# A change to a kernel

A Trainium2 kernel in raw Bass. Each change is traced through the code before it is run; then its result is given, and at the end why.

## The inputs

From the reference program:

~~~python
D_MODEL = 1024
BATCH = 1
SEQ = 256
DEPTH = 2
GRID_W = 64
CTX_LEN = 256
N_MIXERS = 2
Q_BLOCK = 128
NORM_EPS = 1e-6
ROPE_THETA = 10000.0
N_MOD = 6
MLA_HEADS = 8
MLA_Q_RANK = 384
MLA_KV_RANK = 256
MLA_NOPE_DIM = 128
MLA_ROPE_DIM = 64
MLA_V_DIM = 128
GQA_HEADS = 8
GQA_KV_HEADS = 2
GQA_GROUP = GQA_HEADS // GQA_KV_HEADS
GQA_HEAD_DIM = 128
PEER_HEADS = 8
PEER_N_KEYS = 128
PEER_N_EXPERTS = PEER_N_KEYS * PEER_N_KEYS
PEER_KEY_DIM = 256
PEER_HALF_DIM = PEER_KEY_DIM // 2
PEER_TOPK = 16
PEER_CHUNK = 128
kernel_name = 'hybrid_mla_gqa_peer_dit'
_drawn_inputs = setup_inputs
def setup_inputs(seed: int = 0) -> dict:
    key = jax.random.key(seed)
    ks = jax.random.split(key, 64)
    counter = [0]
    def nrm(shape, scale):
        k = ks[counter[0]]
        counter[0] += 1
        return jax.random.normal(k, shape, jnp.float32) * scale
    def gain(n):
        return 1.0 + nrm((n,), 0.02)
    d = D_MODEL
    inp = {
        'x': nrm((BATCH, SEQ, d), 1.0),
        'c': nrm((BATCH, d), 1.0),
        'ctx': nrm((BATCH, CTX_LEN, d), 1.0),
        'c_ctx': nrm((d,), 1.0),
    }
    for i in range(DEPTH):
        pre = 'l%d_' % i
        inp[pre + 'ada_w'] = nrm((d, N_MOD * d), 0.5 * d ** -0.5)
        inp[pre + 'ada_b'] = nrm((N_MOD * d,), 0.01)
        inp[pre + 'norm_mix'] = gain(d)
        inp[pre + 'norm_ffn'] = gain(d)
        if i % N_MIXERS == 0:
            inp[pre + 'mla_w_in'] = nrm((d, MLA_Q_RANK + MLA_KV_RANK + MLA_ROPE_DIM), d ** -0.5)
            inp[pre + 'mla_q_norm'] = gain(MLA_Q_RANK)
            inp[pre + 'mla_w_uq'] = nrm((MLA_Q_RANK, MLA_HEADS * (MLA_NOPE_DIM + MLA_ROPE_DIM)), MLA_Q_RANK ** -0.5)
            inp[pre + 'mla_kv_norm'] = gain(MLA_KV_RANK)
            inp[pre + 'mla_w_ukv'] = nrm((MLA_KV_RANK, MLA_HEADS * (MLA_NOPE_DIM + MLA_V_DIM)), MLA_KV_RANK ** -0.5)
            inp[pre + 'mla_w_o'] = nrm((MLA_HEADS * MLA_V_DIM, d), (MLA_HEADS * MLA_V_DIM) ** -0.5)
        else:
            inp[pre + 'gqa_w_qkv'] = nrm((d, (GQA_HEADS + 2 * GQA_KV_HEADS) * GQA_HEAD_DIM), d ** -0.5)
            inp[pre + 'gqa_q_norm'] = gain(GQA_HEAD_DIM)
            inp[pre + 'gqa_k_norm'] = gain(GQA_HEAD_DIM)
            inp[pre + 'gqa_w_o'] = nrm((GQA_HEADS * GQA_HEAD_DIM, d), (GQA_HEADS * GQA_HEAD_DIM) ** -0.5)
        inp[pre + 'peer_w_query'] = nrm((d, PEER_HEADS * PEER_KEY_DIM), d ** -0.5)
        inp[pre + 'peer_k1'] = nrm((PEER_HEADS, PEER_N_KEYS, PEER_HALF_DIM), PEER_HALF_DIM ** -0.5)
        inp[pre + 'peer_k2'] = nrm((PEER_HEADS, PEER_N_KEYS, PEER_HALF_DIM), PEER_HALF_DIM ** -0.5)
        inp[pre + 'peer_u'] = nrm((PEER_N_EXPERTS, d), d ** -0.5)
        inp[pre + 'peer_v'] = nrm((PEER_N_EXPERTS, d), 1.0)
    inp['norm_out'] = gain(d)
    return inp
def setup_inputs(seed=0):
    import zlib
    import numpy as np
    out = dict(_drawn_inputs(seed))
    spreads = {}
    factors = {'l0_norm_mix': 4.983,
     'l0_mla_q_norm': 7.521,
     'l0_mla_kv_norm': 4.278,
     'l1_ada_b': 2.704,
     'l1_norm_mix': 8.0,
     'l1_gqa_q_norm': 8.0,
     'l1_gqa_k_norm': 8.0,
     'norm_out': 7.697,
     'l1_norm_ffn': 6.757}
    for name, (base, spread) in spreads.items():
        noise = np.random.default_rng([zlib.crc32(name.encode()), seed]).standard_normal(out[name].shape)
        drawn = base * np.exp(spread * noise) if base else spread * noise
        out[name] = __import__('jax').numpy.asarray(drawn.astype(out[name].dtype))
    for name, factor in factors.items():
        out[name] = (out[name] * factor).astype(out[name].dtype)
    return out
~~~

## The kernel

This version passes the check below. Parts that the changes do not touch are left out, as marked.

~~~python
import math
from contextlib import ExitStack
import numpy as np
import concourse.bass as bass
from concourse import mybir
F32, BF16, U32, I32 = mybir.dt.float32, mybir.dt.bfloat16, mybir.dt.uint32, mybir.dt.int32
ALU = mybir.AluOpType
ACT = mybir.ActivationFunctionType
AX = mybir.AxisListType
P = 128
D = 1024
KD = D // P
CTX, SEQ = 256, 256
TOK = CTX + SEQ
NC = TOK // P
CC = CTX // P
EPS = 1e-6
H = 8
NOPE, ROPE = 128, 64
QR, KVR = 384, 256
KQ, KKV = QR // P, KVR // P
HALF = 384
GKV = 2
NKEY = 128
TOPK = 16
MODW = 6 * D
LAYERS = 2
SH_A, SC_A, G_A, SH_F, SC_F, G_F = range(6)
LAT, CON = 0, 1
NEG = -3.0e38
# ... lines 31 to 38 stand in the diff
    def built(self, *args, **more):
        self.phase_sems = []
        build(self, *args, **more)
        self.nc.clear_and_free_semaphores(self.phase_sems)
        self.nc.all_engine_barrier()
    return built
class Kernel:
    def __init__(self, nc, dram, out):
        self.nc, self.dram, self.out = nc, dram, out
        self.names = 0
    def sem(self, name):
        self.names += 1
        handle = self.nc.alloc_semaphore(name=f"{name}_{self.names}")
        self.phase_sems.append(handle)
        return handle
    def lasting_sem(self, name):
        self.names += 1
        return self.ctx.enter_context(self.nc.semaphore(f"{name}_{self.names}"))
    def view(self, region, at, *shape, dtype=None):
        n = int(np.prod(shape))
        v = region[:, at:at + n]
        if dtype is not None:
            v = v.bitcast(dtype)
        if len(shape) == 2:
            v = v.rearrange("p (a b) -> p a b", a=shape[0])
        if len(shape) == 3:
            v = v.rearrange("p (a b c) -> p a b c", a=shape[0], b=shape[1])
        return v
    def build(self):
        nc = self.nc
        with ExitStack() as ctx:
# ... lines 70 to 72 left out
            self.x = sb("x", [P, NC, D])
            self.h = sb("h", [P, NC * D])
            self.hT = self.view(sb("hT", [P, KD * TOK]), 0, KD, TOK)
            self.arena = sb("arena", [P, RING * 2 * D])
            self.aux = sb("aux", [P, 7296])
            self.small = sb("small", [P, 384 + P])
            self.bank = [ctx.enter_context(nc.psum_tensor(f"bank{i}", [P, 512], F32)) for i in range(8)]
            self.loaded_x = self.lasting_sem("loaded_x")
            self.adaln()
# ... lines 82 to 155 stand in the diff
        bc = v(self.arena, 0, 4, D)
        hT = self.hT
        junk = v(self.aux, 0, D)
        ssq, var, std, rstd = (v(self.small, 64 + 4 * i, NC) for i in range(4))
        sem = self.sem
        bc_loaded, sq_done, mean_done, sqrt_done, rstd_done = (sem(n) for n in ("bc_loaded", "sq_done", "mean_done", "sqrt_done", "rstd_done"))
        scaled, h_ready, t_done, t_copied = sem("scaled"), sem("h_ready"), sem("t_done"), sem("t_copied")
        first, n = chunks[0], len(chunks)
        base = layer * MODW
# ... lines 165 to 170 stand in the diff
                        sp.dma_start(bc[:, 2 * kd + j, :], src.broadcast_to([P, D])).then_inc(bc_loaded, 16)
                if prefetch:
                    prefetch(sp)
            @block.scalar
            def _(act):
                act.wait_ge(self.loaded_x, 32)
                for i, c in enumerate(chunks):
                    if i:
                        act.wait_ge(sq_done, i)
                    nc.scalar.activation(junk, self.x[:, c, :], ACT.Square, accum_out=ssq[:, c:c + 1]).then_inc(sq_done, 1)
                act.wait_ge(mean_done, 1)
                nc.scalar.activation(std[:, first:], var[:, first:], ACT.Sqrt).then_inc(sqrt_done, 1)
                for i, c in enumerate(chunks):
                    for q in range(2):
                        act.wait_ge(t_done, 2 * i + q + 1)
                        nc.scalar.copy(hT[:, 4 * q:4 * q + 4, c * P:(c + 1) * P],
                                       self.bank[(2 * i + q) % 8][:].rearrange("p (a b) -> p a b", a=4)).then_inc(t_copied, 1)
            @block.vector
            def _(dve):
                dve.wait_ge(sq_done, n)
                nc.vector.tensor_scalar(var[:, first:], ssq[:, first:], 1.0 / D, EPS, ALU.mult, ALU.add).then_inc(mean_done, 1)
                dve.wait_ge(sqrt_done, 1)
                nc.vector.reciprocal(rstd[:, first:], std[:, first:]).then_inc(rstd_done, 1)
                dve.wait_ge(rstd_done, 1)
                dve.wait_ge(bc_loaded, 64)
                for i, c in enumerate(chunks):
                    hc = self.h[:, c * D:(c + 1) * D]
                    nc.vector.scalar_tensor_tensor(out=hc, in0=self.x[:, c, :], scalar=rstd[:, c:c + 1], in1=bc[:, 2 * kind(c), :],
                                                   op0=ALU.mult, op1=ALU.mult).then_inc(scaled, 1)
                    dve.wait_ge(scaled, i + 1)
                    nc.vector.tensor_tensor(hc, hc, bc[:, 2 * kind(c) + 1, :], ALU.add).then_inc(h_ready, 1)
            @block.tensor
            def _(pe):
                pe.wait_ge(self.loaded_x, 32)
                for i, c in enumerate(chunks):
                    pe.wait_ge(h_ready, i + 1)
                    for q in range(2):
                        for k in range(4):
                            kk = 4 * q + k
                            last = nc.tensor.transpose(self.bank[(2 * i + q) % 8][:, k * P:(k + 1) * P],
                                                       self.h[:, c * D + kk * P:c * D + (kk + 1) * P], self.ident[:])
                        last.then_inc(t_done, 1)
# ... lines 213 to 219 left out
        self.rope_cols = v(self.arena, 7168, TOK)
# ... lines 221 to 231 left out
    def mla_in(self):
        nc, v, sem = self.nc, self.view, self.sem
        hT, rr = self.hT, self.rope_rows
        cT = self.cT = v(self.arena, 8192, 6, TOK)
# ... lines 236 to 241 left out
        an_ready, kr_step, bank_free, t_done, t_copied = (sem(n) for n in ("an_ready", "kr_step", "bank_free", "t_done", "t_copied"))
        with nc.Block() as block:
            @block.tensor
            def _(pe):
                pe.wait_ge(self.w_in_loaded, 48)
                def project(c):
                    for half in range(2):
                        if c >= 2:
                            pe.wait_ge(bank_free, c - 1)
                        for k in range(KD):
                            last = nc.tensor.matmul(self.bank[2 * (c % 2) + half][:, 0:HALF], hT[:, k, c * P:(c + 1) * P],
                                                    self.w_in[:, k, half * HALF:(half + 1) * HALF], start=(k == 0), stop=(k == KD - 1))
                        last.then_inc(a_done, 1)
                def transposes(c):
# ... lines 256 to 258 left out
                    for j in range(6):
                        last = nc.tensor.transpose(self.bank[4 + j // 3][:, (j % 3) * P:(j % 3 + 1) * P], an[:, c % 2, j * P:(j + 1) * P], self.ident[:])
# ... lines 261 to 268 left out
            def _(act):
                for c in range(NC):
                    act.wait_ge(a_done, 2 * c + 2)
                    b = self.bank[2 * (c % 2)], self.bank[2 * (c % 2) + 1]
                    if c:
                        act.wait_ge(sq_done, 2 * c)
                    nc.scalar.activation(junk[:, 0:QR], b[0][:, 0:QR], ACT.Square, accum_out=ssq[:, c, 0:1]).then_inc(sq_done, 1)
                    nc.scalar.activation(junk[:, QR:QR + KVR], b[1][:, 0:KVR], ACT.Square, accum_out=ssq[:, c, 1:2]).then_inc(sq_done, 1)
                    act.wait_ge(mean_done, 2 * c + 2)
                    nc.scalar.activation(std[:, c, :], var[:, c, :], ACT.Sqrt).then_inc(sqrt_done, 1)
                    act.wait_ge(rstd_done, c + 1)
                    if c >= 2:
                        act.wait_ge(t_done, 2 * (c - 1))
                    nc.scalar.mul(an[:, c % 2, 0:QR], b[0][:, 0:QR], rstd[:, c, 0:1]).then_inc(an_ready_a, 1)
                    nc.scalar.mul(an[:, c % 2, QR:QR + KVR], b[1][:, 0:KVR], rstd[:, c, 1:2]).then_inc(an_ready_a, 1)
            @block.vector
            def _(dve):
                step = 0
                for c in range(NC):
                    b1 = self.bank[2 * (c % 2) + 1]
                    dve.wait_ge(sq_done, 2 * c + 2)
                    for j, width in enumerate((QR, KVR)):
                        nc.vector.tensor_scalar(var[:, c, j:j + 1], ssq[:, c, j:j + 1], 1.0 / width, EPS, ALU.mult, ALU.add).then_inc(mean_done, 1)
# ... lines 292 to 295 left out
                    dst = an[:, c % 2, QR + KVR:QR + KVR + ROPE]
                    nc.vector.tensor_tensor(kr[:, 0, 0:ROPE], b1[:, KVR:KVR + ROPE], rr[:, c, 0:ROPE], ALU.mult).then_inc(kr_step, 1)
                    nc.vector.tensor_tensor(kr[:, 1, 0:ROPE], b1[:, KVR + ROPE:KVR + 2 * ROPE], rr[:, c, ROPE:2 * ROPE], ALU.mult).then_inc(kr_step, 1)
                    dve.wait_ge(kr_step, step + 2)
                    nc.vector.tensor_tensor(dst, kr[:, 0, 0:ROPE], kr[:, 1, 0:ROPE], ALU.add).then_inc(kr_step, 1)
                    dve.wait_ge(kr_step, step + 3)
                    nc.vector.tensor_copy(an[:, c % 2, QR + KVR + ROPE:2 * HALF], dst).then_inc(kr_step, 1)
# ... lines 303 to 305 left out
                    dve.wait_ge(an_ready_a, 2 * c + 2)
                    dve.wait_ge(kr_step, step)
                    dve.sem_inc(an_ready, 1)
                    dve.sem_inc(bank_free, 1)
                    for j in range(6):
                        dve.wait_ge(t_done, 2 * c + j // 3 + 1)
                        src, dst = self.bank[4 + j // 3][:, (j % 3) * P:(j % 3 + 1) * P], cT[:, j, c * P:(c + 1) * P]
                        if j < 5:
# ... lines 314 to 320 stand in the diff
        OT = self.hT
# ... lines 322 to 328 stand in the diff
        S_BANK, T_BANK, O_BANK = (3, 4), (5, 6), 7
        lo, hi = chunks[0] * P, (chunks[-1] + 1) * P
        with nc.Block() as block:
            @block.sync
            def _(sp):
# ... lines 334 to 351 stand in the diff
                    for i, (q, k) in enumerate(terms):
                        last = nc.tensor.matmul(self.bank[S_BANK[u % 2]][:, 0:keys_of(c)], q, k, start=(i == 0), stop=(i == len(terms) - 1))
                    last.then_inc(s_done, 1)
                def transposes(u):
                    c = units[u][1]
                    pe.wait_ge(p_ready, u + 1)
                    if u >= 2:
                        pe.wait_ge(pt_copied, u - 1)
                    for t in range(keys_of(c) // P):
                        last = nc.tensor.transpose(self.bank[T_BANK[u % 2]][:, t * P:(t + 1) * P], probs[:, u % 2, t * P:(t + 1) * P], self.ident[:])
                    last.then_inc(pt_done, 1)
                def values(u):
                    hd, c = units[u]
                    pe.wait_ge(pt_copied, u + 1)
                    if u % nch == 0 and hd:
                        pe.wait_ge(o_copied, hd)
                    n = keys_of(c) // P
                    for t in range(n):
                        last = nc.tensor.matmul(self.bank[O_BANK][:, c * P:(c + 1) * P], v_rows(hd, t), pT[:, u % 2, t * P:(t + 1) * P],
                                                start=(t == 0), stop=(t == n - 1))
                    last.then_inc(pv_done, 1)
                if head_proj:
                    proj(0)
                for u in range(U + 2):
                    if u < U:
                        scores(u)
                        if head_proj and u % nch == 1 and units[u][0] + 1 < H:
                            proj(units[u][0] + 1)
                    if 1 <= u <= U:
# ... lines 381 to 386 stand in the diff
                    pre("act", act)
                def exps(u):
                    c = units[u][1]
                    act.wait_ge(mx_done, u + 1)
                    if u >= 2:
                        act.wait_ge(pt_done, u - 1)
                    nc.scalar.activation(probs[:, u % 2, 0:keys_of(c)], self.bank[S_BANK[u % 2]][:, 0:keys_of(c)], ACT.Exp,
                                         bias=nbias[:, u:u + 1], scale=scale, accum_out=rsum[:, u:u + 1]).then_inc(exp_done, 1)
                def copy_pt(u):
                    c = units[u][1]
                    act.wait_ge(pt_done, u + 1)
                    if u >= 2:
# ... lines 399 to 410 stand in the diff
            def _(dve):
                if pre:
                    pre("dve", dve)
                def maxima(u):
                    c = units[u][1]
                    dve.wait_ge(s_done, u + 1)
                    nc.vector.tensor_reduce(nmax[:, u:u + 1], self.bank[S_BANK[u % 2]][:, 0:keys_of(c)], AX.X, ALU.max, negate=True).then_inc(mx, 1)
                    dve.wait_ge(mx, u + 1)
                    nc.vector.tensor_scalar(nbias[:, u:u + 1], nmax[:, u:u + 1], scale, None, ALU.mult).then_inc(mx_done, 1)
                def normalise(u):
                    c = units[u][1]
                    dve.wait_ge(exp_done, u + 1)
                    nc.vector.reciprocal(rinv[:, u:u + 1], rsum[:, u:u + 1]).then_inc(rinv_done, 1)
                    dve.wait_ge(rinv_done, u + 1)
                    pr = probs[:, u % 2, 0:keys_of(c)]
                    nc.vector.tensor_scalar(pr, pr, rinv[:, u:u + 1], None, ALU.mult).then_inc(p_ready, 1)
                def copy_out(hd):
# ... lines 428 to 443 stand in the diff
    def mla_attention(self):
        nc, v = self.nc, self.view
        cT = self.cT
# ... lines 447 to 452 stand in the diff
            if who == "pe":
                eng.wait_ge(self.w_up_loaded, 64)
                for c in range(NC):
                    for n in range(2):
                        for k in range(KKV):
                            last = nc.tensor.matmul(self.bank[2 * c + n][:], cT[:, KQ + k, c * P:(c + 1) * P], self.w_uv[:, k, n * 512:(n + 1) * 512],
                                                    start=(k == 0), stop=(k == KKV - 1))
                        last.then_inc(v_done, 1)
                eng.wait_ge(v_copied, 8)
            if who == "act":
                for i in range(0, 8, 2):
                    eng.wait_ge(v_done, i + 1)
                    nc.scalar.copy(V[:, i // 2, 0:512], self.bank[i][:]).then_inc(v_copied, 1)
            if who == "dve":
# ... lines 467 to 497 stand in the diff
        self.keys = v(self.aux, 3072, NKEY)
        self.diag = v(self.aux, 3712, 2 * GRP, P)
        self.first = [(self.wq, self.keys), (v(self.aux, 3712, KD, P), v(self.small, 384, NKEY))]
        if layer == 1:
            for side in range(2):
                self.first.append((v(self.h, side * KD * P, KD, P), self.x[:, 0, side * NKEY:(side + 1) * NKEY]))
        self.first_loaded = self.lasting_sem("first_loaded")
        for j, (wq, keys) in enumerate(self.first):
            sp.dma_start(wq, self.w_query_rows(layer, j)).then_inc(self.first_loaded, 16)
            sp.dma_start(keys, self.key_rows(layer, j)).then_inc(self.first_loaded, 16)
    @phase
    def peer(self, layer, chunks):
        nc, v, sem = self.nc, self.view, self.sem
# ... lines 511 to 514 left out
        ring = v(self.arena, 0, RING, 2 * D)
        scores = v(self.aux, 0, 2, NC, 2 * NKEY)
# ... lines 517 to 536 left out
        before = 2 * GRP * 2 * D
# ... lines 538 to 555 left out
        Q_BANK, S_BANK = self.bank[4], self.bank[5]
# ... lines 557 to 559 left out
        def job_of(i, it):
            hd, c = place[i]
# ... lines 562 to 572 left out
        with nc.Block() as block:
            @block.sync
            def _(sp):
# ... lines 576 to 579 left out
                for kd in kinds:
                    seg = layer * MODW + G_F * D
# ... lines 582 to 595 left out
            def _(pool):
                nc.gpsimd.iota(iota_i, pattern=[[1, TOPK]], base=0, channel_multiplier=0).then_inc(iota_done, 1)
                with pool.Fori(0, H // 2) as it:
                    for i in range(body):
                        pool.wait_ge(idx_ready, it * body + i + 1)
                        pool.sem_inc(token, 1)
                        for g in range(NG):
                            pool.wait_ge(slots_free, it * (body * NG) + i * NG + g + 1)
                            pool.sem_inc(token, 1)
                            for k in range(g * GRP, (g + 1) * GRP):
                                nc.gpsimd.indirect_dma_start(
                                    out=ring[:, k, :], out_offset=None, in_=table,
                                    in_offset=bass.IndirectOffsetOnAxis(ap=idx[:, i % 2, k:k + 1], axis=0)).then_inc(gathered[k], 16)
# ... lines 609 to 870 left out
    def gqa_in(self):
        nc, v, sem = self.nc, self.view, self.sem
        NQK = H + GKV
        V = self.gV = v(self.arena, 0, NC, GKV * P)
# ... lines 875 to 881 left out
        a_done, sq_done, chain, mean_done, sqrt_done, bank_free, r_ready, t_done, t_copied, v_copied = (
# ... lines 883 to 885 left out
        def src(c, j):
# ... lines 887 to 890 left out
        with nc.Block() as block:
            @block.tensor
            def _(pe):
                pe.wait_ge(self.w_qkv_loaded, 48)
                def project(c):
                    if c >= 2:
                        pe.wait_ge(bank_free, c - 1)
                    for n in ((0, 1, 2) if c >= CC else (2,)):
                        for k in range(KD):
                            last = nc.tensor.matmul(self.bank[3 * (c % 2) + n][:], self.hT[:, k, c * P:(c + 1) * P], self.w_qkv[:, k, n * 512:(n + 1) * 512],
                                                    start=(k == 0), stop=(k == KD - 1))
                    last.then_inc(a_done, 1)
                def transposes(c):
                    pe.wait_ge(r_ready, c + 1)
                    groups = ([list(range(0, 4)), list(range(4, 8))] if c >= CC else []) + [[8, 9]]
                    for i, g in enumerate(groups):
# ... lines 907 to 909 left out
                        for jj, j in enumerate(g):
                            last = nc.tensor.transpose(self.bank[6 + n % 2][:, jj * P:(jj + 1) * P], n3[:, j, :], self.ident[:])
# ... lines 912 to 918 left out
            def _(act):
                for c in range(NC):
                    act.wait_ge(a_done, c + 1)
                    if c:
                        act.wait_ge(sq_done, sq_before[c])
                    for j in heads(c):
                        nc.scalar.activation(junk[:, j, :], src(c, j), ACT.Square, accum_out=ssq[:, c, j:j + 1]).then_inc(sq_done, 1)
                    nc.scalar.copy(V[:, c, :], self.bank[3 * (c % 2) + 2][:, GKV * P:2 * GKV * P]).then_inc(v_copied, 1)
                    act.wait_ge(mean_done, c + 1)
                    j0 = heads(c)[0]
                    nc.scalar.activation(std[:, c, j0:], var[:, c, j0:], ACT.Sqrt).then_inc(sqrt_done, 1)
            @block.vector
            def _(dve):
# ... lines 932 to 936 left out
                for c in range(NC):
# ... lines 938 to 940 left out
                    nc.vector.tensor_scalar(var[:, c, j0:], ssq[:, c, j0:], 1.0 / P, EPS, ALU.mult, ALU.add).then_inc(mean_done, 1)
# ... lines 942 to 949 left out
                    dve.sem_inc(bank_free, 1)
# ... lines 951 to 962 left out
                    link(nc.vector.tensor_tensor(n3[:, hs, :], n3[:, hs, :], n2[:, hs, :], ALU.add))
                    dve.sem_inc(r_ready, 1)
                    cols = slice(c * P, (c + 1) * P)
                    groups = ([(qT, 0, 4), (qT, 4, 4)] if c >= CC else []) + [(kT, 0, 2)]
                    for i, (dst, at, m) in enumerate(groups):
                        n = t_before[c] + i
                        dve.wait_ge(t_done, n + 1)
                        nc.vector.tensor_copy(dst[:, at:at + m, cols], self.bank[6 + n % 2][:, 0:m * P].rearrange("p (a b) -> p a b", b=P)).then_inc(t_copied, 1)
# ... lines 971 to 977 stand in the diff
        every = list(range(NC))
        if i == 0:
            self.norm(0, SH_A, SC_A, every, self.mla_weights)
            self.mla_in()
            self.mla_attention()
            ffn = every
        else:
            self.norm(1, SH_A, SC_A, every, self.gqa_weights)
# ... lines 986 to 990 left out
    def finish(self):
        nc, v, sem = self.nc, self.view, self.sem
# ... lines 993 to 995 left out
        g_loaded, sq_done, mean_done, sqrt_done, rstd_done, o_ready, stored = (
            sem(n) for n in ("g_loaded", "sq_done", "mean_done", "sqrt_done", "rstd_done", "o_ready", "stored"))
        with nc.Block() as block:
            @block.sync
            def _(sp):
                sp.dma_start(gain, self.dram["norm_out"].broadcast_to([P, D])).then_inc(g_loaded, 16)
                for i in range(2):
                    sp.wait_ge(o_ready, i + 1)
                    sp.dma_start(self.out[0, i * P:(i + 1) * P, :], self.h[:, i * D:(i + 1) * D]).then_inc(stored, 16)
                sp.wait_ge(stored, 32)
            @block.scalar
            def _(act):
                for i in range(2):
                    if i:
                        act.wait_ge(sq_done, i)
                    nc.scalar.activation(junk, self.x[:, CC + i, :], ACT.Square, accum_out=ssq[:, i:i + 1]).then_inc(sq_done, 1)
                act.wait_ge(mean_done, 1)
                nc.scalar.activation(std, var, ACT.Sqrt).then_inc(sqrt_done, 1)
            @block.vector
            def _(dve):
                dve.wait_ge(sq_done, 2)
                nc.vector.tensor_scalar(var, ssq, 1.0 / D, EPS, ALU.mult, ALU.add).then_inc(mean_done, 1)
                dve.wait_ge(sqrt_done, 1)
                nc.vector.reciprocal(rstd, std).then_inc(rstd_done, 1)
                dve.wait_ge(rstd_done, 1)
                dve.wait_ge(g_loaded, 16)
                for i in range(2):
                    nc.vector.scalar_tensor_tensor(out=self.h[:, i * D:(i + 1) * D], in0=self.x[:, CC + i, :], scalar=rstd[:, i:i + 1], in1=gain,
                                                   op0=ALU.mult, op1=ALU.mult).then_inc(o_ready, 1)
def rope_tables(rot):
    rows = SEQ // 64
# ... lines 1027 to 1035 left out
def kernel(**inputs):
# ... lines 1037 to 1039 left out
    def tiles(w):
# ... lines 1041 to 1044 left out
    def ahead(w):
        return np.concatenate([w, w[0:4]])
    cos, sin = rope_tables(ROPE)
    gcos, gsin = rope_tables(P)
    w_in = g["l0_mla_w_in"]
    uq = g["l0_mla_w_uq"].reshape(QR, H, NOPE + ROPE)
    uqr = uq[:, :, NOPE:]
    ukv = g["l0_mla_w_ukv"].reshape(KVR, H, 256)
    arrays = {
# ... lines 1054 to 1062 stand in the diff
        "gcol": np.concatenate([g["l0_mla_q_norm"].reshape(KQ, P), g["l0_mla_kv_norm"].reshape(KKV, P)]).T,
        "w_uq": tiles(np.concatenate([uq, swap(uqr, ROPE // 4)], axis=2).reshape(QR, H * 256)),
        "w_uk": tiles(ukv[:, :, :P].reshape(KVR, H * P)),
        "w_uv": tiles(ukv[:, :, P:].reshape(KVR, H * P)),
        "w_o0": tiles(g["l0_mla_w_o"]),
        "w_o1": tiles(g["l1_gqa_w_o"]),
        "w_qkv": tiles(g["l1_gqa_w_qkv"]),
        "rope_g": np.concatenate([gcos, gsin], axis=1).reshape(NC, P, 2 * P).transpose(1, 0, 2),
        "gain_g": np.concatenate([g["l1_gqa_q_norm"], g["l1_gqa_k_norm"]])[None],
# ... lines 1072 to 1079 left out
    dram = {k: nc.dram_tensor(f"in_{k}", a.shape, mybir.dt.from_np(a.dtype), kind="ExternalInput").ap() for k, a in arrays.items()}
# ... lines 1081 to 1085 left out
~~~

## The check

Each version is built for the chip and then run in the instruction-level simulator with its race detector on. The run must end, and the outputs must be finite and agree with the reference within bounds. A version can fail by a data race, a semaphore race, a deadlock, NaN or inf, wrong values, a read of memory that it has not written, or a refusal by the build. The simulator fills memory that was never written with NaN and refuses most reads of bytes that still belong to an earlier tile.

## Change 1, to the kernel above

~~~diff
--- before.py
+++ after.py
@@ -31,8 +31,10 @@
 GRP = 4
 NG = TOPK // GRP
 RING = TOPK
-ADA_SLOTS = 4
-ADA_CHUNK = 512
+Q = 32
+NQ = P // Q
+ADA = NQ * 512
+ADA_ROUNDS = MODW // ADA
 def kind(c):
     return CON if c < CC else LAT
 def phase(build):
@@ -82,74 +84,90 @@
             self.layer(0)
             self.layer(1)
             self.finish()
+    def ada_places(self, layer, rows_at, gains_at):
+        self.rows = self.view(rows_at[0], rows_at[1], ADA_ROUNDS, 512)
+        self.gains = gains_at[0][:, gains_at[1]:gains_at[1] + 512]
+        self.ada_rows_loaded = self.sem("ada_rows_loaded")
+        self.ada_sum, self.ada_added, self.ada_done = self.sem("ada_sum"), self.sem("ada_added"), self.sem("ada_done")
+        self.mod_stored[layer] = self.lasting_sem("mod_stored")
+    def ada_load_rows(self, layer, eng):
+        bias = self.dram["ada_b"][layer:layer + 1, :].rearrange("o (i s n) -> s o i n", s=NQ, n=512)
+        for s in range(NQ):
+            eng.dma_start(self.rows[s * Q:(s + 1) * Q], bias[s].broadcast_to([Q, ADA_ROUNDS, 512])).then_inc(self.ada_rows_loaded, 16)
+            eng.dma_start(self.gains[s * Q:(s + 1) * Q], self.dram["gains"][layer, s:s + 1, :].broadcast_to([Q, 512])).then_inc(self.ada_rows_loaded, 16)
+    def ada_store(self, layer, eng):
+        eng.wait_ge(self.ada_done, 5)
+        dst = self.modd[:, layer * MODW:(layer + 1) * MODW].rearrange("k (i s n) -> s k i n", s=NQ, n=512)
+        for s in range(NQ):
+            eng.dma_start(dst[s], self.rows[s * Q:s * Q + 2]).then_inc(self.mod_stored[layer], 16)
+    def ada_products(self, bank, k, weights):
+        for s in range(NQ):
+            last = self.nc.tensor.matmul(bank[s * Q:(s + 1) * Q, :], self.cs[:, k, :], weights[:, s * 512:(s + 1) * 512],
+                                         start=(k == 0), stop=(k == KD - 1))
+        return last
+    def ada_add(self, bank, i):
+        r = self.rows[:, i, :]
+        return self.nc.vector.tensor_tensor(r, r, bank[:], ALU.add)
+    def ada_scales(self, dve):
+        for i, seg in ((0, SC_A), (2, SC_F)):
+            first = seg * D // 512 - i * NQ
+            r = self.rows[first * Q:(first + 2) * Q, i, :]
+            self.nc.vector.scalar_tensor_tensor(out=r, in0=r, scalar=1.0, in1=self.gains[first * Q:(first + 2) * Q, :],
+                                                op0=ALU.add, op1=ALU.mult).then_inc(self.ada_done, 1)
+        dve.sem_inc(self.ada_done, 3)
+    def ada_weights(self, layer, i, k):
+        return self.dram["ada"][layer, bass.ds(i * KD + k, 1), :, :].rearrange("a p n -> p (a n)")
     @phase
     def adaln(self):
         nc, d, v = self.nc, self.dram, self.view
-        slots = v(self.arena, 0, ADA_SLOTS, KD * ADA_CHUNK)
-        rows = self.arena[0:2, 16384:16384 + LAYERS * MODW]
-        bias = self.aux[0:2, 0:MODW]
-        gains = self.h[0:2, 0:2 * LAYERS * D]
-        cols, cs = v(self.small, 0, KD, 2), v(self.small, 16, KD, 2)
+        slots = v(self.arena, 0, KD, ADA)
+        self.cs = v(self.aux, 7040, KD, Q)
+        cols = v(self.small, 0, KD, 2)
         sem = self.sem
-        loaded_c, loaded_bias, silu_done = sem("loaded_c"), sem("loaded_bias"), sem("silu_done")
-        w_loaded = [sem(f"w_loaded{s}") for s in range(ADA_SLOTS)]
-        w_free, mm_done, bank_free, dve, stored = sem("w_free"), sem("mm_done"), sem("bank_free"), sem("dve_step"), sem("stored")
-        bias_used, bias1_loaded = sem("bias_used"), sem("bias1_loaded")
-        per_layer = MODW // ADA_CHUNK
-        rounds = per_layer // ADA_SLOTS
+        loaded_c, silu_done, cs_zero = sem("loaded_c"), sem("silu_done"), sem("cs_zero")
+        w_loaded = [sem(f"w_loaded{k}") for k in range(KD)]
+        w_free, bank_free = sem("w_free"), sem("bank_free")
         self.modd = nc.dram_tensor("mod_rows", (2, LAYERS * MODW), F32, kind="Internal").ap()
+        self.mod_stored = [None] * LAYERS
+        self.ada_places(0, (self.aux, 0), (self.aux, 1536))
+        bank = self.bank[0]
         with nc.Block() as block:
             @block.sync
             def _(sp):
-                sp.dma_start(cols, d["c_cols"]).then_inc(loaded_c, 16)
-                with sp.Fori(0, LAYERS * rounds) as it:
-                    for s in range(ADA_SLOTS):
-                        sp.wait_ge(w_free, it * ADA_SLOTS + s + 1)
-                        sp.dma_start(slots[:, s, :], d["ada"][bass.ds(it * ADA_SLOTS + s, 1), :, :].rearrange("a p n -> p (a n)")).then_inc(w_loaded[s], 16)
-                sp.wait_ge(dve, 4)
-                sp.dma_start(self.modd, rows).then_inc(stored, 16)
-                sp.wait_ge(stored, 16)
+                with sp.Fori(0, ADA_ROUNDS) as it:
+                    for k in range(KD):
+                        sp.wait_ge(w_free, it * KD + k + 1)
+                        sp.dma_start(slots[:, k, :], self.ada_weights(0, it, k)).then_inc(w_loaded[k], 16)
+                self.ada_store(0, sp)
+                sp.wait_ge(self.mod_stored[0], 16 * NQ)
             @block.scalar
             def _(act):
-                act.dma_start(bias, d["ada_b"][0]).then_inc(loaded_bias, 16)
-                act.dma_start(gains, d["gains"]).then_inc(loaded_bias, 16)
+                act.dma_start(cols, d["c_cols"]).then_inc(loaded_c, 16)
+                self.ada_load_rows(0, act)
                 act.dma_start(self.ident[:], d["ident"]).then_inc(self.loaded_x, 16)
                 act.dma_start(self.x[:], d["tokens"]).then_inc(self.loaded_x, 16)
                 act.wait_ge(loaded_c, 16)
-                nc.scalar.activation(cs, cols, ACT.Silu).then_inc(silu_done, 1)
-                act.wait_ge(bias_used, per_layer)
-                act.dma_start(bias, d["ada_b"][1]).then_inc(bias1_loaded, 16)
+                act.wait_ge(cs_zero, 1)
+                nc.scalar.activation(self.cs[:, :, 0:2], cols, ACT.Silu).then_inc(silu_done, 1)
             @block.tensor
             def _(pe):
+                pe.sem_inc(w_free, KD)
                 pe.wait_ge(silu_done, 1)
-                pe.sem_inc(w_free, ADA_SLOTS)
-                with pe.Fori(0, LAYERS * rounds) as it:
-                    for s in range(ADA_SLOTS):
-                        pe.wait_ge(w_loaded[s], it * 16 + 16)
-                        pe.wait_ge(bank_free, it * ADA_SLOTS + s + 1)
-                        for k in range(KD):
-                            last = nc.tensor.matmul(self.bank[s][0:2, :], cs[:, k, :], slots[:, s, k * ADA_CHUNK:(k + 1) * ADA_CHUNK],
-                                                    start=(k == 0), stop=(k == KD - 1))
-                        last.then_inc(mm_done, 1)
+                with pe.Fori(0, ADA_ROUNDS) as it:
+                    pe.wait_ge(bank_free, it + 1)
+                    for k in range(KD):
+                        pe.wait_ge(w_loaded[k], it * 16 + 16)
+                        self.ada_products(bank, k, slots[:, k, :]).then_inc(w_free, 1)
             @block.vector
-            def _(dve_e):
-                dve_e.sem_inc(bank_free, ADA_SLOTS)
-                for layer in range(LAYERS):
-                    dve_e.wait_ge(loaded_bias if layer == 0 else bias1_loaded, 32 if layer == 0 else 16)
-                    with dve_e.Fori(0, rounds) as it:
-                        for s in range(ADA_SLOTS):
-                            dve_e.wait_ge(mm_done, it * ADA_SLOTS + layer * per_layer + s + 1)
-                            nc.vector.tensor_tensor(rows[:, bass.ds(it * (ADA_SLOTS * ADA_CHUNK) + layer * MODW + s * ADA_CHUNK, ADA_CHUNK)],
-                                                    self.bank[s][0:2, :],
-                                                    bias[:, bass.ds(it * (ADA_SLOTS * ADA_CHUNK) + s * ADA_CHUNK, ADA_CHUNK)],
-                                                    ALU.add).then_inc(bank_free, 1)
-                            dve_e.sem_inc(w_free, 1)
-                    dve_e.wait_ge(bank_free, ADA_SLOTS + (layer + 1) * per_layer)
-                    dve_e.sem_inc(bias_used, per_layer)
-                    for n, seg in enumerate((SC_A, SC_F)):
-                        r = rows[:, layer * MODW + seg * D:layer * MODW + (seg + 1) * D]
-                        g = gains[:, (2 * layer + n) * D:(2 * layer + n + 1) * D]
-                        nc.vector.scalar_tensor_tensor(out=r, in0=r, scalar=1.0, in1=g, op0=ALU.add, op1=ALU.mult).then_inc(dve, 1)
+            def _(dve):
+                nc.vector.memset(self.cs, 0.0).then_inc(cs_zero, 1)
+                dve.sem_inc(bank_free, 1)
+                dve.wait_ge(self.ada_rows_loaded, 32 * NQ)
+                for i in range(ADA_ROUNDS):
+                    dve.wait_ge(w_free, (i + 2) * KD)
+                    self.ada_add(bank, i).then_inc(bank_free, 1)
+                dve.wait_ge(bank_free, 1 + ADA_ROUNDS)
+                self.ada_scales(dve)
     @phase
     def norm(self, layer, seg_sh, seg_sc, chunks, prefetch=None):
         nc, v = self.nc, self.view
@@ -165,6 +183,7 @@
         with nc.Block() as block:
             @block.sync
             def _(sp):
+                sp.wait_ge(self.mod_stored[layer], 16 * NQ)
                 for kd in (LAT, CON):
                     for j, seg in enumerate((seg_sc, seg_sh)):
                         src = self.modd[kd:kd + 1, base + seg * D:base + (seg + 1) * D]
@@ -314,7 +333,7 @@
                             nc.vector.tensor_scalar(dst, src, self.gcol[:, j:j + 1], None, ALU.mult).then_inc(t_copied, 1)
                         else:
                             nc.vector.tensor_copy(dst, src).then_inc(t_copied, 1)
-    def attention(self, layer, chunks, keys_of, v_rows, v_tiles_of, score_terms, scale, head_proj=None, pre=None):
+    def attention(self, layer, chunks, keys_of, v_rows, score_terms, scale, head_proj=None, pre=None, between=None):
         nc, v, sem = self.nc, self.view, self.sem
         probs = v(self.aux, 0, 2, TOK)
         pT = v(self.aux, 1024, 2, TOK)
@@ -322,7 +341,7 @@
         nmax, nbias, rsum, rinv = (v(self.small, 128 + 32 * i, 32) for i in range(4))
         s_done, mx, mx_done, exp_done, rinv_done, p_ready, pt_done, pt_copied, pv_done, o_done, o_copied = (
             sem(n) for n in ("s_done", "mx", "mx_done", "exp_done", "rinv_done", "p_ready", "pt_done", "pt_copied", "pv_done", "o_done", "o_copied"))
-        proj_done, proj_copied = sem("proj_done"), sem("proj_copied")
+        proj_done = sem("proj_done")
         nch = len(chunks)
         units = [(hd, c) for hd in range(H) for c in chunks]
         U = len(units)
@@ -334,18 +353,18 @@
                 if pre:
                     pre("sp", sp)
                 self.first_queries(layer, sp)
+                if between:
+                    between("sp", sp, 0)
             @block.tensor
             def _(pe):
                 if pre:
                     pre("pe", pe)
                 def proj(hd):
-                    if hd:
-                        pe.wait_ge(proj_copied, 3 * hd)
                     head_proj("pe", pe, hd, proj_done)
                 def scores(u):
                     hd, c = units[u]
                     if head_proj:
-                        pe.wait_ge(proj_copied, 3 * hd + 3)
+                        head_proj("scores", pe, hd)
                     if u >= 2:
                         pe.wait_ge(exp_done, u - 1)
                     terms = score_terms(hd, c)
@@ -381,6 +400,8 @@
                         transposes(u - 1)
                     if u >= 2:
                         values(u - 2)
+                    if between:
+                        between("pe", pe, u)
             @block.scalar
             def _(act):
                 if pre:
@@ -399,12 +420,12 @@
                         act.wait_ge(pv_done, u - 1)
                     nc.scalar.copy(pT[:, u % 2, 0:keys_of(c)], self.bank[T_BANK[u % 2]][:, 0:keys_of(c)]).then_inc(pt_copied, 1)
                 if head_proj:
-                    head_proj("act", act, 0, proj_copied, proj_done, s_done)
+                    head_proj("act", act, 0, proj_done, s_done)
                 for u in range(U + 1):
                     if u < U:
                         exps(u)
                         if head_proj and u % nch == 1 and units[u][0] + 1 < H:
-                            head_proj("act", act, units[u][0] + 1, proj_copied, proj_done, s_done)
+                            head_proj("act", act, units[u][0] + 1, proj_done, s_done)
                     if u >= 1:
                         copy_pt(u - 1)
             @block.vector
@@ -428,16 +449,18 @@
                     dve.wait_ge(pv_done, nch * (hd + 1))
                     nc.vector.tensor_copy(OT[:, hd, lo:hi], self.bank[O_BANK][:, lo:hi]).then_inc(o_copied, 1)
                 if head_proj:
-                    head_proj("dve", dve, 0, proj_copied, proj_done, s_done)
+                    head_proj("dve", dve, 0, proj_done, s_done)
                 for u in range(U + 1):
                     if u < U:
                         maxima(u)
                         if head_proj and u % nch == 1 and units[u][0] + 1 < H:
-                            head_proj("dve", dve, units[u][0] + 1, proj_copied, proj_done, s_done)
+                            head_proj("dve", dve, units[u][0] + 1, proj_done, s_done)
                     if u >= 1:
                         normalise(u - 1)
                     if u > nch and (u - 1) % nch == 0:
                         copy_out((u - 1) // nch - 1)
+                    if between:
+                        between("dve", dve, u)
                 if nch > 1:
                     copy_out(H - 1)
     @phase
@@ -447,6 +470,13 @@
         V = v(self.arena, 0, NC, D)
         qn, qr, kn = (v(self.arena, 4096 + 1024 * i, 2, TOK) for i in range(3))
         v_done, v_copied = self.sem("v_done"), self.sem("v_copied")
+        qk_copied, rot_copied = self.sem("qk_copied"), self.sem("rot_copied")
+        ada_slots = [v(self.h, 0, ADA), v(self.h, ADA, ADA), v(self.arena, 21504, ADA)]
+        w_loaded = [self.sem(f"ada_loaded{i}") for i in range(len(ada_slots))]
+        w_used, bank_read = self.sem("ada_used"), self.sem("ada_bank_read")
+        self.ada_places(1, (self.aux, 4736), (self.arena, 21504 + ADA))
+        ada_bank = self.bank[2]
+        steps = ADA_ROUNDS * KD
         def pre(who, eng):
             if who == "sp":
                 eng.dma_start(self.w_o, self.dram["w_o0"]).then_inc(self.w_o_loaded, 16)
@@ -467,31 +497,65 @@
                 for i in range(1, 8, 2):
                     eng.wait_ge(v_done, i + 1)
                     nc.vector.tensor_copy(V[:, i // 2, 512:1024], self.bank[i][:]).then_inc(v_copied, 1)
+        def between(who, eng, u):
+            if who == "sp":
+                self.ada_load_rows(1, eng)
+                for n in range(steps):
+                    if n >= len(ada_slots):
+                        eng.wait_ge(w_used, n - len(ada_slots) + 1)
+                    eng.dma_start(ada_slots[n % len(ada_slots)], self.ada_weights(1, n // KD, n % KD)).then_inc(w_loaded[n % len(ada_slots)], 16)
+                self.ada_store(1, eng)
+                eng.wait_ge(self.mod_stored[1], 16 * NQ)
+            if who == "pe" and 3 <= u < 3 + steps:
+                n = u - 3
+                eng.wait_ge(w_loaded[n % len(ada_slots)], 16 * (n // len(ada_slots) + 1))
+                if n and n % KD == 0:
+                    eng.wait_ge(bank_read, n // KD)
+                self.ada_products(ada_bank, n % KD, ada_slots[n % len(ada_slots)]).then_inc(w_used, 1)
+            if who == "dve" and u > 3 and (u - 2) % KD == 0 and (u - 2) // KD <= ADA_ROUNDS:
+                i = (u - 2) // KD - 1
+                if i == 0:
+                    eng.wait_ge(self.ada_rows_loaded, 32 * NQ)
+                eng.wait_ge(w_used, (i + 1) * KD)
+                self.ada_add(ada_bank, i).then_inc(bank_read, 1)
+                if i == ADA_ROUNDS - 1:
+                    eng.wait_ge(bank_read, ADA_ROUNDS)
+                    self.ada_scales(eng)
         def head_proj(who, eng, hd, *sems):
+            if who == "scores":
+                eng.wait_ge(qk_copied, 2 * hd + 2)
+                eng.wait_ge(rot_copied, hd + 1)
+                return
             if who == "pe":
                 done, = sems
                 for j in range(3):
+                    if j == 0 and hd:
+                        eng.wait_ge(qk_copied, 2 * hd)
+                    if j == 1 and hd:
+                        eng.wait_ge(rot_copied, hd)
+                    if j == 2:
+                        eng.wait_ge(qk_copied, 2 * hd + 1)
                     src, w, tiles = [(0, self.w_uq[:, :, hd * 256:hd * 256 + 128], KQ), (0, self.w_uq[:, :, hd * 256 + 128:hd * 256 + 256], KQ),
                                      (KQ, self.w_uk[:, :, hd * P:(hd + 1) * P], KKV)][j]
                     for k in range(tiles):
-                        last = nc.tensor.matmul(self.bank[j][:], w[:, k, :], cT[:, src + k, :], start=(k == 0), stop=(k == tiles - 1))
+                        last = nc.tensor.matmul(self.bank[j % 2][:], w[:, k, :], cT[:, src + k, :], start=(k == 0), stop=(k == tiles - 1))
                     last.then_inc(done, 1)
                 return
-            copied, done, s_done = sems
+            done, s_done = sems
             if hd >= 2:
                 eng.wait_ge(s_done, NC * (hd - 1))
             if who == "act":
                 for j, dst in ((0, qn), (2, kn)):
                     eng.wait_ge(done, 3 * hd + j + 1)
-                    nc.scalar.copy(dst[:, hd % 2, :], self.bank[j][:]).then_inc(copied, 1)
+                    nc.scalar.copy(dst[:, hd % 2, :], self.bank[j % 2][:]).then_inc(qk_copied, 1)
             else:
                 eng.wait_ge(done, 3 * hd + 2)
-                nc.vector.tensor_tensor(qr[:, hd % 2, :], self.bank[1][:], self.rope_cols, ALU.mult).then_inc(copied, 1)
+                nc.vector.tensor_tensor(qr[:, hd % 2, :], self.bank[1][:], self.rope_cols, ALU.mult).then_inc(rot_copied, 1)
         self.attention(
-            0, list(range(NC)), lambda c: CTX if c < CC else TOK, lambda hd, t: V[:, t, hd * P:(hd + 1) * P], None,
+            0, list(range(NC)), lambda c: CTX if c < CC else TOK, lambda hd, t: V[:, t, hd * P:(hd + 1) * P],
             lambda hd, c: [(qn[:, hd % 2, c * P:(c + 1) * P], kn[:, hd % 2, 0:CTX if c < CC else TOK]),
                            (qr[:, hd % 2, c * P:(c + 1) * P], cT[:, 5, 0:CTX if c < CC else TOK])],
-            1.0 / math.sqrt(NOPE + ROPE), head_proj, pre)
+            1.0 / math.sqrt(NOPE + ROPE), head_proj, pre, between)
     def first_queries(self, layer, sp):
         v = self.view
         self.wq = v(self.aux, 2048, KD, P)
@@ -971,7 +1035,7 @@
     @phase
     def gqa_attention(self):
         self.attention(
-            1, list(range(CC, NC)), lambda c: TOK, lambda hd, t: self.gV[:, t, (hd // 4) * P:(hd // 4 + 1) * P], None,
+            1, list(range(CC, NC)), lambda c: TOK, lambda hd, t: self.gV[:, t, (hd // 4) * P:(hd // 4 + 1) * P],
             lambda hd, c: [(self.gqT[:, hd, c * P:(c + 1) * P], self.gkT[:, hd // 4, :])],
             1.0 / math.sqrt(P))
     def layer(self, i):
@@ -1054,9 +1118,9 @@
         "c_cols": np.stack([g["c"][0], g["c_ctx"]]).reshape(2, KD, P).transpose(2, 1, 0),
         "tokens": np.concatenate([g["ctx"][0], g["x"][0]]).reshape(NC, P, D).transpose(1, 0, 2),
         "ident": np.eye(P, dtype=np.float32),
-        "ada": np.concatenate([g[f"l{i}_ada_w"].reshape(KD, P, MODW // ADA_CHUNK, ADA_CHUNK).transpose(2, 1, 0, 3).reshape(-1, P, KD * ADA_CHUNK) for i in range(LAYERS)]),
-        "ada_b": np.stack([np.stack([g[f"l{i}_ada_b"]] * 2) for i in range(LAYERS)]),
-        "gains": np.stack([np.concatenate([g[f"l{i}_{n}"] for i in range(LAYERS) for n in ("norm_mix", "norm_ffn")])] * 2),
+        "ada": np.stack([g[f"l{i}_ada_w"].reshape(KD, P, ADA_ROUNDS, ADA).transpose(2, 0, 1, 3).reshape(-1, P, ADA) for i in range(LAYERS)]),
+        "ada_b": np.stack([g[f"l{i}_ada_b"] for i in range(LAYERS)]),
+        "gains": np.stack([np.concatenate([g[f"l{i}_norm_ffn"], g[f"l{i}_norm_mix"]]).reshape(NQ, 512) for i in range(LAYERS)]),
         "w_in": tiles(np.concatenate([w_in, swap(w_in[:, QR + KVR:], ROPE // 4)], axis=1)),
         "rope_rows": np.concatenate([cos, sin], axis=1).reshape(NC, P, 2 * ROPE).transpose(1, 0, 2),
         "rope_cols": np.concatenate([cos, sin], axis=1).T,
~~~

### Trace

1. Inventory, in diff order.
 - Constants: Q=32, NQ=4, ADA=2048, ADA_ROUNDS=6144/2048=3.
 - New helpers: `rows` (1536 columns), `gains` (512), the `ada_*` semaphores, and lasting `mod_stored[layer]`.
 - `adaln` rewritten for layer 0 only: slots arena 0..16384, `cs` aux 7040..7296, bank 0, semaphores `w_free`, `bank_free`, `w_loaded[k]`, `cs_zero`.
 - `norm`: SP waits `mod_stored[layer]` at 64.
 - `attention`: drops `v_tiles_of` and `proj_copied`, adds `between`.
 - `mla_attention`: layer 1's product in bank 2, slots h 0..4096 and arena 21504..23552, gains arena 23552..24064, rows aux 4736..6272. `head_proj` uses banks 0, 1, 0 with `qk_copied` and `rot_copied`.
 - `gqa_attention` drops one argument. Host arrays `ada`, `ada_b`, `gains` are reshaped.

2. Layout of the weights. `ada` per layer becomes (KD,P,3,2048), transposed to (3,KD,P,2048), flattened to 24 blocks. `bass.ds(i * KD + k, 1)` selects round i, contraction tile k; the rearrange gives [128, 2048]. `cols` is [P, KD, 2] with the same k and p split. Slice s covers output columns i*2048 + s*512, which matches "(i s n)" in both bias and destination.

3. Quadrants. `bank[s * Q:(s + 1) * Q, :]` starts at 0, 32, 64, 96 with 32 output partitions from the 32 columns of `cs[:, k, :]`. Do four open groups in one bank clear one another with `start=(k == 0)`? The Trainium skill's PSUM page puts the zero region at the bank times the quadrants written, so each start clears only its own quadrant. Its TensorE page permits these output starts. N is 512 fp32, one bank exactly.

4. Is all of `cs` defined? The `memset` writes [128, 8, 32] and increments `cs_zero`; ACT waits 1, then writes columns 0:2; PE waits `silu_done`. Range: 7040+256=7296, the exact size of aux. Rows 2..31 of each quadrant hold bias plus zero, finite.

5. `adaln` semaphores. PE adds 8 to `w_free` first. SP round 0 needs 1..8, round 1 slot 0 needs 9, met by the first product's last matmul. Last trip: 2*8+7+1=24, below the final 32. DVE waits 16, 24, 32, each meaning a round's eight products are complete. PE matmuls complete in order, so the increment on s=3 covers s=0..2. `bank_free`: 1 from DVE; PE waits 1, 2, 3; round 1 starts only after add 0 has read bank 0. DVE ends waiting for 4 = 1+3. `w_loaded[k]` sees 16, 32, 48 with one DMA in flight each, because slot k is refilled only after its product.

6. Rows. Eight DMAs of 16 make 128 = `32 * NQ`, waited before the first add. `rows` 0..1536 and gains 1536..2048 miss `cs`. The add has one PSUM input and one SBUF input, in place: legal for VectorE.

7. `ada_scales`: SC_A=1 gives first=2, partitions 64..128 of round 0, columns 1024..2047. SC_F=4 gives 8-8=0, partitions 0..64 of round 2, columns 4096..5119. Host gains put `norm_ffn` in s=0,1 and `norm_mix` in s=2,3; both match. Could `sem_inc(self.ada_done, 3)` release the store early? The total is 1+1+3=5 and the wait is 5, so both scalings are required, and the preceding wait covers the adds.

8. Store: `dst[s]` is [2, 3, 512] and the source is partitions s*32, s*32+1, being `c` then `c_ctx`, in line with LAT=0 and CON=1. Four DMAs give 64. SP waits 64 in the block, so modd is landed before the phase ends, for later readers too. `mod_stored` is lasting, so phase clearing does not zero it before `norm` waits.

9. `head_proj` in banks 0, 1, 0. Head 0: j=0 writes bank 0; ACT copies qn, `qk_copied`=1; PE j=2 waits 1, writes bank 0; ACT copies kn, 2. Head 1 j=0 waits 2, j=1 waits `rot_copied` 1, j=2 waits 3. Head 7: 14, 7, 15. Each overwrite follows the copy of the previous contents. `scores` waits 2*hd+2 and hd+1. The double buffers keep `s_done` at NC*(hd-1).

10. Does PE's new wait inside `proj` deadlock? At u=5, PE issues scores(5), then proj(2), whose j=2 waits `qk_copied` 5. ACT reaches that copy after exps(5), which needs `mx_done` 6 (DVE maxima(5), needing scores(5), already issued) and `pt_done` 4 (transposes(3), PE iteration 4). DVE before maxima(5) needs only `exp_done` 4 for normalise(3). ACT's copy_pt(3) before exps(5) needs `pv_done` 2, from values(1) at PE iteration 3. No cycle. At the last, u=25 with head 7, the same offsets hold.

11. `between` on PE runs n=0..23 at u=3..26. SP for n>=3 waits `w_used` n-2, the use of slot n-3; `w_loaded` waits 16*(n//3+1), each slot with one DMA in flight. DVE fires at u=10, 18, 26 with i=0, 1, 2, waiting 8, 16, 24. For u=10, PE must finish iteration 10: transposes(9) needs normalise(9), placed before `between` in DVE iteration 10; values(8) needs copy_out(1) at DVE iteration 9, which needs values(7) of PE iteration 9. It completes. PE n=8 at u=11 waits `bank_read` 1, made at DVE iteration 10. At u=26 the adds are waited at 3, then scaled. SP holds nothing anybody else needs behind its waits.

12. Bank 2 was used in `pre`; PE's `eng.wait_ge(v_copied, 8)` closes that. S is 3,4, T 5,6, O 7: disjoint.

13. Space in the MLA phase. V 0..4096, qn/qr/kn to 7168, rope 7168..7680, cT 8192..11264; the new arena range starts at 21504. Aux: probs and pT to 2048, wq and keys to 3200, the second pair 3712..4736; rows begin at 4736, end 6272. h is not read in the printed layer-0 attention. Places of `w_uq`, `w_uk`, `w_uv`, `w_o` are left out. Their widths are 6144+2048+2048=10240, and 11264+10240=21504, which meets the new start but does not prove the placement.

14. `cs` must survive `norm` and `mla_in` for layer 1. Norm's `junk` is aux 0..1024; the `mla_in` and weight placements are left out. No printed line overwrites 7040..7296.

15. Call sites: "act"/"dve" pass `proj_done, s_done` and unpack two; "pe" unpacks one; "scores" returns before unpacking. `gqa_attention` omits the removed argument, and its `between` is None.

16. Weighing. No printed line shows a fault. The riskiest accesses are PE reading `cs` a few phases later, and bank 0 shared by qn and kn; the latter closes with `eng.wait_ge(qk_copied, 2 * hd + 1)`, the former rests partly on left-out placements. The forecast is a pass.

Verdict before the run: it passes the check (chance of passing: 80 in 100).

### Result

The version passed the check.

## Why change 1 passed

A near version failed with a data race:

~~~text
RaceCondition: Single-core race (core 0)
WRITE(aux) without proper synchronization with prior op READ(aux) that updates mod_stored_56 to 16, but this WRITE only waited on mod_stored_56 >= 0 since its last clear or decrement (5 increments before that are not counted). Both are SDMA packets (numbered per (queue, engine) ring, over the whole run, in the order their producers registered them): prior is packets on HWDGE queue of SP (qSPDynamicHW) engines 0,1 (#76 on engine 0); current is packets on HWDGE queue of SP (qSPDynamicHW) engines 0,1,2,3,4,5,6,7,8,9,10,11,12,13,14,15 (#87 on engine 0): the two DMAs spray these bytes over their en [cut]
[cut]
~~~

From that version to this one:

~~~diff
--- before.py
+++ after.py
@@ -506,4 +506,5 @@
                     eng.dma_start(ada_slots[n % len(ada_slots)], self.ada_weights(1, n // KD, n % KD)).then_inc(w_loaded[n % len(ada_slots)], 16)
                 self.ada_store(1, eng)
+                eng.wait_ge(self.mod_stored[1], 16 * NQ)
             if who == "pe" and 3 <= u < 3 + steps:
                 n = u - 3
~~~

The weak place is the end of layer 0's attention. `self.ada_store(1, eng)` starts four SP DMAs that read `self.rows`, which `self.ada_places(1, (self.aux, 4736), (self.arena, 21504 + ADA))` puts in aux at 4736 to 6272. Later phases use aux again. `eng.wait_ge(self.mod_stored[1], 16 * NQ)` keeps SP in the block until all four have posted, 64 in all, so the reads are finished before the phase ends.

The near version lacks only that line. Its message names a READ(aux) that takes `mod_stored_56` to 16, on engines 0,1. That fits one store of two partitions. A later SP WRITE(aux) had waited only for `>= 0`. Which load writes is not printed; likely it is one of a following phase.

Nothing else closes it. `sp.wait_ge(self.mod_stored[layer], 16 * NQ)` in `norm` watches index 0 for layer 0, and `mod_stored[1]` only once layer 1 starts. `all_engine_barrier()` shows no wait on this semaphore. Sharing the SP queue gives no order here either: the message puts the read on engines 0,1 and the write on engines 0 to 15, so the two DMAs spray these bytes differently, and the Trainium skill's page on DMA bandwidth and descriptors makes the full completion count the ordering a kernel has. That rule and the message decide the case.

On a chip. No chip run of this version is shown, and a pass in the simulator leaves that open.

The trace in hindsight. The forecast was right. Step 8 closes the store only in `adaln`; no step takes up the layer 1 wait in `between`, the one the near run shows to be needed. Step 11 is false in "SP holds nothing anybody else needs behind its waits": the load of n=3 stands behind `w_used` 1, and PE's product 3 needs it. It is safe because product 0 comes first. Step 10 is false in "needs only `exp_done` 4": maxima(4) also waits `s_done` 5, and head 1's rotation waits `proj_done` 5, both already supplied. Steps 13 and 14 rested on left-out placements of weights and scratch; the pass settles, for the simulator, that `cs` survives until layer 1's products in layer 0's attention and that `w_uq`, `w_uk`, `w_uv` and `w_o` miss the new slots. Step 13 also names four weights under "Their widths" but sums only three: `w_o`, 8 tiles of 1024 columns or 8192 in all, is missing from the 10240.

To carry over. When a store to DRAM is moved into another phase, check that something waits for its full completion count before its SBUF source is written again; a wait by the reader of the DRAM data may come too late for that.
